# A change to a kernel

A Trainium2 kernel in raw Bass. Each change is traced through the code before it is run; then its result is given, and at the end why.

## The inputs

From the reference program:

~~~python
D_MODEL = 1024
BATCH = 1
SEQ = 512
DEPTH = 2
N_MIXERS = 2
CHUNK = 128
GMLP_WIDTH = D_MODEL
GMLP_GROUPS = 8
GMLP_GROUP_DIM = GMLP_WIDTH // GMLP_GROUPS
RWKV_HEAD = 64
RWKV_HEADS = D_MODEL // RWKV_HEAD
DECAY_LORA = 64
AAA_LORA = 64
MV_LORA = 32
GATE_LORA = 160
D_FF = 4 * D_MODEL
N_A = (DEPTH + 1) // 2
N_B = DEPTH // 2
N_VRES = max(N_B - 1, 0)
ALPHA = (2.0 * DEPTH) ** 0.25
BETA = (8.0 * DEPTH) ** -0.25
LN_EPS = 1e-5
GN_EPS = 64e-5
kernel_name = 'hybrid_gmlp_rwkv7_deepnorm_trunk'
~~~

The reference program's inputs, by name, type and shape:

~~~text
x: float32 [1, 512, 1024]
ln1_g: float32 [2, 1024]
ln1_b: float32 [2, 1024]
ln2_g: float32 [2, 1024]
ln2_b: float32 [2, 1024]
ffn_w1: float32 [2, 1024, 4096]
ffn_w2: float32 [2, 4096, 1024]
gm_w_in: float32 [1, 1024, 2048]
gm_vn_g: float32 [1, 1024]
gm_vn_b: float32 [1, 1024]
gm_ws: float32 [1, 8, 128, 128]
gm_bs: float32 [1, 8, 128]
gm_w_out: float32 [1, 1024, 1024]
rw_mu: float32 [1, 6, 1024]
rw_w_rkv: float32 [1, 3, 1024, 1024]
rw_w0: float32 [1, 1024]
rw_w1: float32 [1, 1024, 64]
rw_w2: float32 [1, 64, 1024]
rw_a0: float32 [1, 1024]
rw_a1: float32 [1, 1024, 64]
rw_a2: float32 [1, 64, 1024]
rw_g1: float32 [1, 1024, 160]
rw_g2: float32 [1, 160, 1024]
rw_k_k: float32 [1, 1024]
rw_k_a: float32 [1, 1024]
rw_r_k: float32 [1, 16, 64]
rw_gn_g: float32 [1, 1024]
rw_gn_b: float32 [1, 1024]
rw_w_o: float32 [1, 1024, 1024]
rw_v0: float32 [0, 1024]
rw_v1: float32 [0, 1024, 32]
rw_v2: float32 [0, 32, 1024]
~~~

## The kernel

This version passes the check below. Parts that the changes do not touch are left out, as marked.

~~~python
import math
from contextlib import ExitStack
import concourse.bass as bass
from concourse import mybir
P = 128
SLOTS = 4
LN_EPS = 1e-5
GN_EPS = 64e-5
BASE = 8
LEVELS = (8, 16)
Q = 32
ALU = mybir.AluOpType
ACT = mybir.ActivationFunctionType
AX = mybir.AxisListType
F32 = mybir.dt.float32
F32R = mybir.dt.float32r
class Tally:
    def __init__(self, sem):
        self.sem, self.n = sem, 0
    def inc(self, instruction):
        instruction.then_inc(self.sem, 1)
        self.n += 1
# ... lines 23 to 29 stand in the diff
        return 16 * (self.t + 1)
    def loaded_late(self):
        return 16 * (self.i // 3 + 1)
def trunk(nc, x, ln1_g, ln1_b, ln2_g, ln2_b, ffn_w1, ffn_w2, gm_w_in, gm_vn_g, gm_vn_b, gm_ws, gm_bs,
          gm_w_out, rw_mu, rw_w_rkv, rw_w0, rw_w1, rw_w2, rw_a0, rw_a1, rw_a2, rw_g1, rw_g2, rw_k_k,
          rw_k_a, rw_r_k, rw_gn_g, rw_gn_b, rw_w_o, out):
    _, S, D = x.shape
    depth, _, FF = ffn_w1.shape
    GROUPS = gm_ws.shape[1]
    TT, KT, FT = S // P, D // P, FF // P
    ALPHA = (2.0 * depth) ** 0.25
    HALF = D // 2
    HEADS, N = rw_r_k.shape[1:]
    LORA, GLORA = rw_w1.shape[2], rw_g1.shape[2]
    HH = HEADS // 2
    PAIRS = HH // 2
    DECAY = -math.exp(-0.5)
    MID = P // 2
    FAR = BASE - 1
    ROW_COLS = HH * FAR * FAR
# ... lines 50 to 63 left out
    row_products = [s[0] for s in stream if s[1] == "rows"]
    normed = ("gm_out", "down0", "rw_out", "down1")
    SLABS = sum(s[2] for s in stream)
    first_slab, first_act, at, act_at = {}, {}, 0, 0
    for name, kind, count, _ in stream:
        first_slab[name] = at
# ... lines 70 to 73 left out
    with ExitStack() as ctx:
# ... lines 75 to 84 left out
        place = {}
# ... lines 86 to 90 left out
        a_hi = sb("a_hi", [P, SLOTS, S], F32R)
        a_lo = sb("a_lo", [P, SLOTS, S], F32R)
# ... lines 93 to 111 left out
        cursor = [0, 0]
        def over(name, shape, dtype=F32):
            size = 4
            for n in shape[1:]:
                size *= n
            where, cursor[0] = cursor[0], cursor[0] + (size + 31) // 32 * 32
            assert cursor[0] <= cursor[1], name
            return sb(name, shape, dtype, at=where)
# ... lines 120 to 124 left out
        keep_block = over("keep_block", [P, P])
        keep_near = over("keep_near", [P, Q])
# ... lines 127 to 171 left out
        p_prev0, p_inv0, p_mid0 = (sb(name, [P, HALF], at=place["turned4"] + (PAIRS * 4 * P + m * HALF) * 4)
                                   for m, name in enumerate(("p_prev0", "p_inv0", "p_mid0")))
        kkn, scratch, k_gain = (over(name, [P, HALF]) for name in ("kkn", "scratch", "k_gain"))
        block_n = over("block_n", [P, HH, BASE])
# ... lines 176 to 179 left out
        cursor[:] = place["raw"] + D * 4, place["x_tok"]
# ... lines 181 to 197 stand in the diff
        spare_turned = sb("spare_turned", [P, 2, D], F32R, at=place["turned4"])
        spare_k_k = sb("spare_k_k", [P, D], F32R, at=place["k_k"])
# ... lines 200 to 216 left out
        bank = [ctx.enter_context(nc.psum_tensor(f"bank{b}", [P, S], F32)) for b in range(8)]
        raw_in = [sem(f"raw_in{j}") for j in range(SLOTS)]
        w_hi_ready, w_lo_ready, slab_used = sem("w_hi_ready"), sem("w_lo_ready"), sem("slab_used")
        a_hi_ready, a_lo_ready = sem("a_hi_ready"), sem("a_lo_ready")
        a_hi_begun, a_lo_begun = sem("a_hi_begun"), sem("a_lo_begun")
        tile_summed, half_summed, x_half = sem("tile_summed"), sem("half_summed"), sem("x_half")
# ... lines 223 to 241 left out
        bank_projected, proj_read = sem("bank_projected"), sem("proj_read")
        stage_out = [sem("stage_out0"), sem("stage_out1")]
# ... lines 244 to 247 left out
        cum_summed, lx_ready, exp_ready = sem("cum_summed"), sem("lx_ready"), sem("exp_ready")
        kk_scaled, kk_squared, ss_ready, norm_ready, k_ready = (
            sem("kk_scaled"), sem("kk_squared"), sem("ss_ready"), sem("norm_ready"), sem("k_ready"))
        tok_ready, rk_ready, turned_summed, turned_ready = sem("tok_ready"), sem("rk_ready"), sem("turned_summed"), sem("turned_ready")
        gram_summed, gram_ready, base_ready = sem("gram_summed"), sem("gram_ready"), sem("base_ready")
        spread_ready, replicated, base_linked = sem("spread_ready"), sem("replicated"), sem("base_linked")
        diag_ready, level_ready, level_summed, left_ready, level_grown, corner_ready, placed = (
            sem("diag_ready"), sem("level_ready"), sem("level_summed"), sem("left_ready"), sem("level_grown"),
            sem("corner_ready"), sem("placed"))
        passing_ready, k_linked, zeroed = sem("passing_ready"), sem("k_linked"), sem("zeroed")
# ... lines 258 to 268 left out
        STEPS = 2 * TT
        CUM, X_BANK, U_BANK, Y_BANK, LEVEL, ROWS = 4, 5, 6, 7, 0, 1
# ... lines 271 to 288 stand in the diff
        def _(sp):
            def load(name, source, i, j):
                n0 = first_slab[name]
                if n0 + j >= SLOTS or not isinstance(i, int) or i > 0:
                    sp.wait_ge(w_lo_ready, i * SLOTS + (n0 + j - SLOTS + 1))
# ... lines 294 to 306 left out
            for name, _, count, source in stream:
                if count == KT:
                    for i in range(count // SLOTS):
                        for j in range(SLOTS):
                            if (name, i, j) == ("v", 0, 1):
                                for t in range(TT):
                                    sp.dma_start(x_tok[:, t, :], x[0, t * P:(t + 1) * P, :]).then_inc(x_in[t], 16)
                            if (name, i, j) == ("rw_out", 0, 1):
                                for z in range(2):
                                    sp.wait_ge(stage_out[z], 16 * 2 * TT // 2)
                                for b in range(8):
# ... lines 318 to 332 stand in the diff
                                sp.wait_ge(y_summed, STEPS - 1)
                            load(name, source, i, j)
                        if (name, i) == ("v", 0):
                            sp.dma_start(ws_in[:], gm_ws[0].rearrange("g t s -> t g s")).then_inc(ws_arrived, 16)
                            sp.dma_start(mu_rows[:], rw_mu[0].rearrange("m (k p) -> (m k) p", p=P)).then_inc(mu_in, 16)
# ... lines 338 to 390 left out
        def _(pool):
# ... lines 392 to 448 left out
            def level_of(q, level):
# ... lines 450 to 456 stand in the diff
                pool.wait_ge(level_grown, q.nth(2, 2))
                if q.i >= 2:
# ... lines 459 to 474 stand in the diff
                    nc.gpsimd.tensor_tensor(now[:, KK, :], now[:, KK, :], k_gain[:], ALU.add).then_inc(k_ready, 1)
# ... lines 476 to 481 left out
            def bonus_terms(n):
# ... lines 483 to 494 left out
                def link(k, instruction):
                    instruction.then_inc(pool_linked, 1)
                    pool.wait_ge(pool_linked, s.nth(3, k))
# ... lines 498 to 506 left out
            def iteration(q, s, n, before):
# ... lines 508 to 513 left out
                if n and before:
                    pool.wait_ge(gram_ready, n.nth(HH, 1))
                if before:
                    finish(before)
# ... lines 518 to 530 stand in the diff
                if j < 2:
                    pool.wait_ge(tok_ready, 4 * STEPS)
                elif j == 2:
                    pool.wait_ge(y_summed, STEPS - 1)
# ... lines 535 to 544 left out
            low_groups(first_slab["rw_out"] // SLOTS + 2, SLABS // SLOTS)
        @block.scalar
        def _(act):
# ... lines 548 to 714 left out
            def square_kk(n):
                act.wait_ge(kk_scaled, n.nth(1, 1))
                nc.scalar.activation(scratch[:], kkn[:], ACT.Square).then_inc(kk_squared, 1)
            def norm_of(n):
                act.wait_ge(ss_ready, n.nth(1, 1))
                nc.scalar.activation(small[:, NORM, :], small[:, SQ, :], ACT.Sqrt).then_inc(norm_ready, 1)
# ... lines 721 to 737 stand in the diff
                act.wait_ge(a_hi_ready, first_act["key"] + 2)
                nc.scalar.activation(a_hi[:, k % SLOTS, :], mix[:, k % SLOTS, :], ACT.Copy).then_inc(a_hi_ready, 1)
# ... lines 740 to 747 left out
            for u, name in enumerate(products):
# ... lines 749 to 756 left out
# ... lines 757 to 783 stand in the diff
                    for z in range(2):
                        act.wait_ge(stage_out[z], 16 * 3 * TT // 2)
                act.wait_ge(x_summed, s.nth(1, 1))
                nc.scalar.activation(xs[TOP, :], bank[X_BANK][TOP, :], ACT.Copy).then_inc(chain_copied, 1)
            def copy_ua(s):
                act.wait_ge(ua_summed, s.nth(1, 1))
                nc.scalar.activation(us[TOP, :], bank[U_BANK][TOP, :], ACT.Copy).then_inc(chain_copied, 1)
            def copy_xb(s):
                act.wait_ge(x_carried, s.nth(1, 1))
                nc.scalar.activation(xs[BOTTOM, :], bank[X_BANK][BOTTOM, :], ACT.Copy).then_inc(chain_copied, 1)
            def copy_ub(s):
                act.wait_ge(ub_summed, s.nth(1, 1))
# ... lines 796 to 802 stand in the diff
# ... lines 803 to 809 left out
            def square_y(s):
                act.wait_ge(yc_ready, s.nth(1, 1))
                nc.scalar.activation(y_square[:], yc[:, s.i % 2, :], ACT.Square).then_inc(yq_ready, 1)
# ... lines 813 to 846 left out
            def std_y(s):
                act.wait_ge(yvar_ready, s.nth(1, 1))
# ... lines 849 to 872 stand in the diff
                    norm_of(n)
# ... lines 874 to 892 stand in the diff
                act.wait_ge(raw_in[j], 16 * (first_slab["rw_out"] // SLOTS + 1))
                act.wait_ge(y_summed, STEPS - 1)
                act.wait_ge(tok_ready, 4 * STEPS)
                act.wait_ge(rk_ready, STEPS)
                nc.scalar.activation(out_hi[j], raw[:, j, :], ACT.Copy).then_inc(w_hi_ready, 1)
# ... lines 898 to 949 left out
        def _(dve):
# ... lines 951 to 1165 left out
            def scale_kk(n):
                dve.wait_ge(early_in[n.half], n.loaded())
                nc.vector.tensor_tensor(kkn[:], early[:, n.half, KK, :], k_k[:, n.half * HALF:(n.half + 1) * HALF],
                                        ALU.mult).then_inc(kk_scaled, 1)
            def sum_kk(n):
                dve.wait_ge(kk_squared, n.nth(1, 1))
                nc.vector.tensor_reduce(small[:, SQ, :], by_head(scratch[:]), AX.X, ALU.add).then_inc(ss_ready, 1)
            def decay_before(n):
                dve.wait_ge(cum_summed, n.nth(1, 1))
                nc.vector.scalar_tensor_tensor(exponents(n)[0][:], early[:, n.half, SIG, :], -DECAY, bank[decay_banks(n)[0]][:],
                                               ALU.mult, ALU.add).then_inc(lx_ready, 1)
            def normalise_kk(n):
                dve.wait_ge(norm_ready, n.nth(1, 1))
                prep_link(n, 1, nc.vector.tensor_scalar(small[:, NORM, :], small[:, NORM, :], 1e-12, None, ALU.max))
                prep_link(n, 2, nc.vector.reciprocal(small[:, RNORM, :], small[:, NORM, :]))
                prep_link(n, 3, nc.vector.tensor_tensor(by_head(kkn[:]), by_head(kkn[:]), per_head(RNORM), ALU.mult))
            def scale_b(n):
                prep_link(n, 4, nc.vector.scalar_tensor_tensor(scratch[:], kkn[:], -1.0, early[:, n.half, AA, :],
                                                               ALU.mult, ALU.mult))
# ... lines 1185 to 1204 stand in the diff
                if n.i >= 4:
                    dve.wait_ge(late_used, n.i - 3)
                nc.vector.tensor_reduce(small[:, BONUS + n.i % 4, :], by_head(rk[:]), AX.X, ALU.add
                                        ).then_inc(bonus_ready, 1)
            def state_decay(s):
                if s.i + 2 >= STEPS:
                    return
                dve.wait_ge(exp_ready, 4 * (s.i + 2) + 1)
                if s.i:
                    dve.wait_ge(start_ready, s.i)
                nc.vector.tensor_tensor(passing[:], decays[:, s.i % 3, :, 1], decays[:, (s.i + 2) % 3, :, 0],
                                        ALU.mult).then_inc(passing_ready, 1)
            def centre_y(s):
# ... lines 1218 to 1237 left out
            def all_heads(mask):
                return mask[:].unsqueeze(1).broadcast_to([P, HH, Q])
            LINKS = 1 + 2 * (BASE - 1) + 2
# ... lines 1241 to 1248 stand in the diff
                    nc.vector.tensor_tensor(gram[:, n.half, h:h + 3:2, 2 * g:2 * g + 2, :],
                                            bank[gram_banks(n, g)[b]][:].rearrange("p (e a t) -> p e a t", e=2, a=2),
                                            keep_before[:].unsqueeze(1).broadcast_to([P, 2, 2, P]),
# ... lines 1252 to 1261 stand in the diff
            def invert_blocks(q):
                dve.wait_ge(replicated, q.nth(1, 1))
                block_rows = bank[ROWS][:, 0:ROW_COLS].rearrange("p (j h c) -> p h j c", j=FAR, h=HH)
                for c in range(1, BASE):
                    link(q, 2 * c + 1, nc.vector.tensor_tensor(terms[:, :, c, 0:c], block_inv[:, :, 0:c],
                                                               block_rows[:, :, 0:c, c - 1], ALU.mult))
                    link(q, 2 * c + 2, nc.vector.tensor_reduce(block_inv[:, :, c:c + 1], terms[:, :, c, 0:c + 1],
                                                               AX.X, ALU.add))
                if q.i:
# ... lines 1271 to 1296 stand in the diff
                    variance_y(before)
                sum_bonus(q)
# ... lines 1299 to 1302 left out
                    rstd_y(before)
# ... lines 1304 to 1318 stand in the diff
            first_step, last_step = Step(0), Step(STEPS - 1)
            scale_kk(first_step)
# ... lines 1321 to 1328 left out
            for c in range(BASE):
                here = select[:, c:c + 1].broadcast_to([P, HH])
# ... lines 1331 to 1339 stand in the diff
                dve.wait_ge(*ready)
# ... lines 1341 to 1387 left out
        def _(pe):
# ... lines 1389 to 1391 left out
            def row_tile(j, t, start, stop, hi=None, lo=None):
# ... lines 1393 to 1399 left out
            def half_tile(j, t, h, stop, left=(a_hi, a_lo)):
                tok, col = slice(t * P, (t + 1) * P), slice(h * HALF, (h + 1) * HALF)
                hi, lo = left
                nc.tensor.matmul(bank[2 * t + h][:], hi[:, j, tok], w_hi[:, j, col], start=False, stop=False)
# ... lines 1404 to 1410 stand in the diff
                    pe.wait_ge(w_lo_ready, i * SLOTS + (n0 + j + 1))
                    pe.wait_ge(a_hi_ready, i * SLOTS + (m0 + j + 1))
                    pe.wait_ge(a_lo_ready, i * SLOTS + (m0 + j + 1))
                def group(i, start):
                    for j in range(SLOTS):
# ... lines 1416 to 1420 left out
                        last.then_inc(slab_used, 1)
                if not begun:
                    group(0, True)
# ... lines 1424 to 1429 stand in the diff
                        for j in range(SLOTS):
# ... lines 1431 to 1453 left out
                    for j in range(SLOTS):
                        if t == 0:
                            arrived(count // SLOTS - 1, j)
# ... lines 1457 to 1464 stand in the diff
                    for t in range(2, TT):
# ... lines 1466 to 1612 left out
            def log_decays(n):
# ... lines 1614 to 1621 stand in the diff
                for p in range(PAIRS):
                    last = nc.tensor.matmul(bank[halves_bank][:, 2 * p:2 * p + 2], sig[:, p * P:(p + 1) * P],
                                            halves[:], start=True, stop=True)
                last.then_inc(cum_summed, 1)
            def turn_ab(n):
# ... lines 1627 to 1633 left out
            def turn_rk(n):
                pe.wait_ge(tok_ready, n.nth(4, 4))
                for p in range(PAIRS):
                    c = slice(p * P, (p + 1) * P)
# ... lines 1638 to 1649 stand in the diff
                            pe.wait_ge(yc_ready, n.i - 1)
                        elif not g:
                            pe.wait_ge(turned_ready, n.nth(PAIRS, max(b, p) + 1))
# ... lines 1653 to 1659 left out
            first_step = Step(0)
            def within_value(t, j):
                if (t, j) == (1, 0):
# ... lines 1663 to 1677 stand in the diff
                else:
# ... lines 1679 to 1690 stand in the diff
                    for m in range(P // Q):
                        last = nc.tensor.matmul(out[quadrant(m), h * Q:(h + 1) * Q], a[quadrant(m), h, :],
                                                b[quadrant(m), h, :], start=True, stop=True)
                return last
            def level_left(q, level):
                if level == 0:
                    pe.wait_ge(base_ready, q.nth(1, 1))
                    pe.wait_ge(corner_ready, q.nth(2, 0))
                    if q.i + 1 < STEPS:
                        pe.wait_ge(exp_ready, 4 * (q.i + 1) + 1)
# ... lines 1701 to 1724 stand in the diff
            def x_product(s):
# ... lines 1726 to 1739 left out
            def u_top(s):
# ... lines 1741 to 1749 left out
            def x_carry(s):
                pe.wait_ge(chain_copied, s.nth(4, 2))
                for h in range(HH):
                    last = nc.tensor.matmul(head(bank[X_BANK], h)[BOTTOM, :], gram[TOP, s.half, h, B_A, BOTTOM],
                                            head(us, h)[TOP, :], start=False, stop=True, skip_group_check=True)
                last.then_inc(x_carried, 1)
            def u_bottom(s):
                pe.wait_ge(chain_copied, s.nth(4, 3))
                for h in range(HH):
                    last = nc.tensor.matmul(head(bank[U_BANK], h)[BOTTOM, :], inverse[BOTTOM, s.half, h, :],
                                            head(xs, h)[BOTTOM, :], start=True, stop=True)
                last.then_inc(ub_summed, 1)
# ... lines 1762 to 1790 left out
            def y_rest(s):
                pe.wait_ge(chain_copied, s.nth(4, 4))
                for h in range(HH):
                    last = nc.tensor.matmul(head(bank[Y_BANK], h), gram[:, s.half, h, B_R, :], head(us, h), start=False,
                                            stop=True, skip_group_check=True)
                last.then_inc(y_summed, 1)
            def turn_y(t, h):
# ... lines 1798 to 1800 left out
                for k in range(4):
                    last = nc.tensor.transpose(bank[TURN_BANK[2 * t + h]][:, k * P:(k + 1) * P],
# ... lines 1803 to 1834 stand in the diff
                corner_left(q)
                if n:
                    turn_rk(n)
                corner_right(q)
# ... lines 1839 to 1845 stand in the diff
            turn_y(2, 1)
# ... lines 1847 to 1898 left out
~~~

## The check

Each version is built for the chip and then run in the instruction-level simulator with its race detector on. The run must end, and the outputs must be finite and agree with the reference within bounds. A version can fail by a data race, a semaphore race, a deadlock, NaN or inf, wrong values, a read of memory that it has not written, or a refusal by the build. The simulator fills memory that was never written with NaN and refuses most reads of bytes that still belong to an earlier tile. The race detector takes semaphore waits and drains, with what follows from them, as order. Queue order serves between TensorE's matmuls and transposes, except in the row-tile case below; on another engine it does not order a compute instruction's write after an earlier compute instruction's read, whatever the distance. It also counts as data races, when nothing orders them, two engines on one PSUM bank and 32-partition quadrant, reads included; two matmuls from different row tiles of one tiling mode into one bank and quadrant; and two Pool instructions in which different Q7 cores both read or both write the same 16 partitions, the cores being counted from each operand's start partition. A wait on an engine's compute instruction covers its earlier compute instructions. Most reads of SBUF or PSUM bytes last written under another tensor's name are refused, padding included.

## Change 1, to the kernel above

~~~diff
--- before.py
+++ after.py
@@ -23,7 +23,7 @@
         return self.n
 class Step:
     def __init__(self, i):
-        self.i, self.t, self.half = i, i // 2, i % 2
+        self.i, self.t, self.half, self.later = i, i // 2, i % 2, min(i, 1)
     def nth(self, per_step, k):
         return self.i * per_step + k
     def loaded(self):
@@ -181,17 +181,25 @@
         gram = over("gram", [P, 2, HH, 4, P])
         B_A, B_R, K_A, K_R = range(4)
         inverse = over("inverse", [P, 2, HH, 2 * Q])
-        diag, in_block, grown, grown_t, left = (over(name, [P, HH, Q]) for name in
-                                                ("diag", "in_block", "grown", "grown_t", "left"))
-        level_m = [over(f"level_m{b}", [P, HH, Q]) for b in LEVELS]
+        later = {name: over(name, [P, HH, Q]) for name in ("diag", "in_block", "grown", "grown_t", "left")}
+        later_m = [over(f"level_m{b}", [P, HH, Q]) for b in LEVELS]
+        cursor[0] = place["a_hi"]
         rk = over("rk", [P, HALF])
-        spread = over("spread", [P, ROW_COLS])
         p_mid, p_inv, p_prev = (over(name, [P, HALF]) for name in ("p_mid", "p_inv", "p_prev"))
+        assert cursor[0] == place["a_lo"]
         k_rest = over("k_rest", [P, D])
+        later["spread"] = over("spread", [P, ROW_COLS])
         bonus_v = over("bonus_v", [P, HALF])
         assert cursor[0] <= cursor[1] - TT * D * 4
         cursor[0] = cursor[1] - TT * D * 4
         y_tok = over("y_tok", [P, TT, D])
+        cursor[:] = place["y_tok"], place["y_tok"] + TT * D * 4
+        first = {name: over(f"first_{name}", [P, HH, Q]) for name in ("diag", "in_block", "grown", "grown_t", "left")}
+        first_m = [over(f"first_level_m{b}", [P, HH, Q]) for b in LEVELS]
+        first["spread"] = over("first_spread", [P, ROW_COLS])
+        diag, in_block, grown, grown_t, left, spread = (
+            (first[name], later[name]) for name in ("diag", "in_block", "grown", "grown_t", "left", "spread"))
+        level_m = (first_m, later_m)
         yT = sb("yT", [P, KT, S], at=place["tok_ar"])
         spare = sb("spare", [P, 4, D], F32R, at=place["early"])
         spare_kk = sb("spare_kk", [P, D], F32R, at=place["kkn"])
@@ -271,18 +279,23 @@
         GRAM = (2, 3, 5, 6)
         K_GRAM = (CUM, Y_BANK, 2, 3)
         def gram_banks(n, g=0):
-            return (K_GRAM if g else GRAM) if n.i else (0, 1, 2, 3)
+            if n.i == 0:
+                return (2, 3, 2, 3) if g else (0, 1, 2, 3)
+            return K_GRAM if g else GRAM
         def decay_banks(n):
             return (CUM, LEVEL) if n.i else (0, 1)
         def exponents(n):
-            return (p_prev, p_inv, p_mid) if n.i else (p_prev0, p_inv0, p_mid0)
+            return (p_prev, p_inv, p_mid) if n.i > 1 else (p_prev0, p_inv0, p_mid0)
+        def exp_done(n):
+            prev, inv, mid = (4, 2, 3) if n.i == 1 else (2, 3, 4)
+            return n.nth(4, prev), n.nth(4, inv), n.nth(4, mid)
         WA_BANK, G_BANK = (0, 0, 4, 4), (4, 6, 0, 2)
         TURN_BANK = (2, 2, 3, 3, 4, 4, 6, 7)
         def quadrant(m):
             return slice(Q * m, Q * (m + 1))
         def steps(iteration):
-            for i in range(STEPS):
-                iteration(Step(i), Step(i - 1) if i else None, Step(i + 1) if i + 1 < STEPS else None,
+            for i in range(1, STEPS):
+                iteration(Step(i), Step(i - 1), Step(i + 1) if i + 1 < STEPS else None,
                           Step(i - 2) if i > 1 else None)
         block = ctx.enter_context(nc.Block())
         @block.sync
@@ -318,15 +331,18 @@
                                     sp.wait_ge(low_out[b], 32 if b < 4 else 16)
                                 load_early(0, 0)
                                 load_early(0, 1)
-                                for z in range(2):
-                                    sp.wait_ge(stage_out[z], 16 * 3 * TT // 2)
                                 for step in range(3):
+                                    if step % 2 == 0:
+                                        sp.wait_ge(stage_out[step // 2], 16 * (2 * TT // 2 + 1))
                                     load_late(step)
                                 for step in range(2, STEPS + 2):
                                     if step < STEPS:
                                         sp.wait_ge(tok_ready, 4 * (step - 1))
                                         sp.wait_ge(rk_ready, step - 1)
                                         load_early(step // 2, step % 2)
+                                    if step == 5:
+                                        for z in range(2):
+                                            sp.wait_ge(stage_out[z], 16 * 3 * TT // 2)
                                     if step > 4:
                                         sp.wait_ge(late_used, step - 4)
                                         load_late(step - 2)
@@ -450,7 +466,7 @@
                 pool.wait_ge(spread_ready, q.nth(1, 1))
                 if q.i:
                     pool.wait_ge(level_summed, q.nth(6, 0) - 6 + 2 * level + 1)
-                nc.gpsimd.tensor_tensor(level_m[level][:], diag[:],
+                nc.gpsimd.tensor_tensor(level_m[q.later][level][:], diag[q.later][:],
                                         keep_level[level][:].unsqueeze(1).broadcast_to([P, HH, Q]), ALU.mult
                                         ).then_inc(level_ready, 1)
             def place_diagonal(q):
@@ -459,16 +475,16 @@
                     pool.wait_ge(ub_summed, q.i - 1)
                 for m in range(P // Q):
                     nc.gpsimd.tensor_copy(inverse[quadrant(m), q.half, :, Q * (m % 2):Q * (m % 2 + 1)],
-                                          grown[quadrant(m), :, :]).then_inc(placed, 1)
+                                          grown[q.later][quadrant(m), :, :]).then_inc(placed, 1)
                 pool.wait_ge(placed, q.nth(4, 4))
             def scale_k(n):
                 now, gain = early[:, n.half], k_a[:, n.half * HALF:(n.half + 1) * HALF]
                 def link(k, instruction):
                     instruction.then_inc(k_linked, 1)
-                    pool.wait_ge(k_linked, n.nth(2, k) + (1 if n.i else 0))
+                    pool.wait_ge(k_linked, n.nth(2, k) + min(n.i, 2))
                 pool.wait_ge(early_in[n.half], n.loaded())
                 link(1, nc.gpsimd.tensor_tensor(k_gain[:], now[:, AA, :], gain, ALU.mult))
-                if n.i == 0:
+                if n.i < 2:
                     link(2, nc.gpsimd.tensor_tensor(k_gain[:], k_gain[:], gain, ALU.subtract))
                     pool.wait_ge(kk_scaled, n.nth(1, 1))
                     link(3, nc.gpsimd.tensor_tensor(k_gain[:], k_gain[:], now[:, KK, :], ALU.mult))
@@ -518,13 +534,20 @@
             pool.wait_ge(a_lo_ready, first_act["value"] + KT)
             scale_k(Step(0))
             then(nc.gpsimd.memset(start[:], 0.0))
-            pool.wait_ge(slab_used, first_slab["rw_out"])
+            pool.wait_ge(tok_ready, 4)
+            scale_k(Step(1))
+            pool.wait_ge(slab_used, first_slab["rw_out"] - 3)
+            bonus_terms(Step(0))
+            pool.wait_ge(slab_used, first_slab["rw_out"] - 2)
             then(nc.gpsimd.memset(inverse[:], 0.0))
             nc.gpsimd.tensor_scalar(k_rest[:], k_a[:], -1.0, 1.0, ALU.mult, ALU.add).then_inc(zeroed, 1)
             pool.wait_ge(zeroed, 1)
+            for level in range(len(LEVELS)):
+                level_of(Step(0), level)
+            bonus_terms(Step(1))
+            place_diagonal(Step(0))
             for z in range(2):
                 pool.wait_ge(stage_out[z], 16 * 3 * TT // 2)
-            bonus_terms(Step(0))
             steps(iteration)
             def low_out(j):
                 pool.wait_ge(w_hi_ready, first_slab["rw_out"] + j + 1)
@@ -721,17 +744,31 @@
             def decays_of(n):
                 prev, inv, mid = exponents(n)
                 cum, halves_bank = decay_banks(n)
-                act.wait_ge(lx_ready, n.nth(1, 1))
+                act.wait_ge(cum_summed, n.nth(1, 1))
                 nc.scalar.activation(decays[:, n.i % 3], bank[halves_bank][:, 0:2 * PAIRS].rearrange("p (a b) -> p a b", b=2),
                                      ACT.Exp).then_inc(exp_ready, 1)
-                nc.scalar.activation(prev[:], prev[:], ACT.Exp).then_inc(exp_ready, 1)
+                def exp_prev():
+                    act.wait_ge(lx_ready, n.nth(1, 1))
+                    nc.scalar.activation(prev[:], prev[:], ACT.Exp).then_inc(exp_ready, 1)
+                if n.i != 1:
+                    exp_prev()
                 nc.scalar.activation(inv[:], bank[cum][:], ACT.Exp, scale=-1.0).then_inc(exp_ready, 1)
                 nc.scalar.activation(mid[:], bank[cum][:], ACT.Exp).then_inc(exp_ready, 1)
+                if n.i == 1:
+                    exp_prev()
             def turned_pairs(n):
                 for p in range(PAIRS):
                     act.wait_ge(turned_summed, n.nth(PAIRS, p + 1))
                     nc.scalar.activation(turned4[:, n.half, p].rearrange("p a t -> p (a t)"), bank[gram_banks(n)[p]][:],
                                          ACT.Copy).then_inc(turned_ready, 1)
+            def copy_diagonal(q):
+                act.wait_ge(gram_ready, q.nth(HH, PAIRS))
+                if q.i:
+                    act.wait_ge(level_ready, q.nth(2, 0))
+                    act.wait_ge(spread_ready, q.nth(1, 0))
+                for m in range(P // Q):
+                    nc.scalar.activation(diag[q.later][quadrant(m), :, :], gram[quadrant(m), q.half, :, B_A, quadrant(m)], ACT.Copy
+                                         ).then_inc(diag_ready, 1)
             products = ("key", "receptance", "value")
             def left_operand(u, k):
                 act.wait_ge(x_mixed, u * KT + k + 1)
@@ -757,27 +794,25 @@
                 if name == "value":
                     square_kk(Step(0))
                     norm_of(Step(0))
-                for t in range(TT):
-                    if t < TT - 1:
+                for t in range(TT - 1 if name == "value" else TT):
+                    if name == "value" and t == 2:
+                        pass
+                    elif t < TT - 1:
                         act.wait_ge(tile_summed, row_products.index(name) * (TT - 1) + t + 1)
                     else:
                         if name != "value":
                             next_weights(name, KT)
                             left_operand(u + 1, 0)
                         act.wait_ge(slab_used, n0 + KT)
+                    if name == "value" and t == 2:
+                        turned_pairs(Step(0))
+                        square_kk(Step(1))
+                        norm_of(Step(1))
+                        copy_diagonal(Step(0))
+                        act.wait_ge(tile_summed, row_products.index(name) * (TT - 1) + t + 1)
                     projected(u, t)
                     if name == "value" and t == 0:
                         decays_of(Step(0))
-                    if name == "value" and t == 2:
-                        turned_pairs(Step(0))
-            def copy_diagonal(q):
-                act.wait_ge(gram_ready, q.nth(HH, PAIRS))
-                if q.i:
-                    act.wait_ge(level_ready, q.nth(2, 0))
-                    act.wait_ge(spread_ready, q.nth(1, 0))
-                for m in range(P // Q):
-                    nc.scalar.activation(diag[quadrant(m), :, :], gram[quadrant(m), q.half, :, B_A, quadrant(m)], ACT.Copy
-                                         ).then_inc(diag_ready, 1)
             TOP, BOTTOM = slice(0, MID), slice(MID, P)
             def copy_xa(s):
                 if s.i == 0:
@@ -796,7 +831,7 @@
                 nc.scalar.activation(us[BOTTOM, :], bank[U_BANK][BOTTOM, :], ACT.Copy).then_inc(chain_copied, 1)
             def copy_left(q, level):
                 act.wait_ge(level_summed, q.nth(6, 2 * level + 1))
-                nc.scalar.activation(left[:].rearrange("p h c -> p (h c)"), bank[LEVEL][:, 0:HH * Q], ACT.Copy
+                nc.scalar.activation(left[q.later][:].rearrange("p h c -> p (h c)"), bank[LEVEL][:, 0:HH * Q], ACT.Copy
                                      ).then_inc(left_ready, 1)
             def copy_corner(q):
                 act.wait_ge(level_summed, q.nth(6, 6))
@@ -849,24 +884,20 @@
                 nc.scalar.activation(small[:, YSTD, :], small[:, YVAR, :], ACT.Sqrt).then_inc(ystd_ready, 1)
             def iteration(q, s, n, before):
                 copy_diagonal(q)
-                if s:
-                    copy_xa(s)
+                copy_xa(s)
                 if n:
                     square_kk(n)
                 if before:
                     scale_bonus(before)
-                if s:
-                    copy_ua(s)
+                copy_ua(s)
                 if n:
                     decays_of(n)
                 else:
                     for t in range(TT - 1):
                         turned_y(t, 0)
-                if s:
-                    copy_xb(s)
+                copy_xb(s)
                 copy_left(q, 0)
-                if s:
-                    copy_ub(s)
+                copy_ub(s)
                 if before:
                     std_y(before)
                 if n:
@@ -874,19 +905,24 @@
                 copy_left(q, 1)
                 if before:
                     scale_y(before)
-                if s:
-                    pass_state(s, range(0, PAIRS - 1))
+                pass_state(s, range(0, PAIRS - 1))
                 copy_left(q, 2)
-                if s:
-                    pass_state(s, range(PAIRS - 1, PAIRS))
+                pass_state(s, range(PAIRS - 1, PAIRS))
                 if n:
                     turned_pairs(n)
                 else:
                     for t in range(TT - 2):
                         turned_y(t, 1)
                 copy_corner(q)
-                if s:
-                    square_y(s)
+                square_y(s)
+            decays_of(Step(1))
+            copy_left(Step(0), 0)
+            act.wait_ge(slab_used, first_slab["rw_out"])
+            projected(2, TT - 1)
+            copy_left(Step(0), 1)
+            copy_left(Step(0), 2)
+            turned_pairs(Step(1))
+            copy_corner(Step(0))
             steps(iteration)
             last_step = Step(STEPS - 1)
             def round_out(j):
@@ -1185,20 +1221,21 @@
             def decay_ab(n):
                 if n.i:
                     dve.wait_ge(turned_summed, n.nth(PAIRS, 0))
-                dve.wait_ge(exp_ready, n.nth(4, 2))
+                prev_done, inv_done, _ = exp_done(n)
+                dve.wait_ge(exp_ready, prev_done)
                 nc.vector.tensor_tensor(tok_ar[:, A_, :], kkn[:], exponents(n)[0][:], ALU.mult).then_inc(tok_ready, 1)
-                dve.wait_ge(exp_ready, n.nth(4, 3))
+                dve.wait_ge(exp_ready, inv_done)
                 if n.i >= 3:
                     dve.wait_ge(s_summed, n.i - 2)
                 nc.vector.tensor_tensor(tok_bk[:, n.i % 3, 0, :], scratch[:], exponents(n)[1][:], ALU.mult).then_inc(tok_ready, 1)
             def decay_k(n):
                 now = early[:, n.half]
                 dve.wait_ge(k_ready, n.nth(1, 1))
-                dve.wait_ge(exp_ready, n.nth(4, 3))
+                dve.wait_ge(exp_ready, exp_done(n)[1])
                 nc.vector.tensor_tensor(tok_bk[:, n.i % 3, 1, :], now[:, KK, :], exponents(n)[1][:], ALU.mult).then_inc(tok_ready, 1)
             def decay_r(n):
                 now = early[:, n.half]
-                dve.wait_ge(exp_ready, n.nth(4, 4))
+                dve.wait_ge(exp_ready, exp_done(n)[2])
                 nc.vector.tensor_tensor(tok_ar[:, R_, :], now[:, RR, :], exponents(n)[2][:], ALU.mult).then_inc(tok_ready, 1)
             def sum_bonus(n):
                 dve.wait_ge(rk_ready, n.nth(1, 1))
@@ -1241,8 +1278,8 @@
             def link(q, k, instruction):
                 instruction.then_inc(base_linked, 1)
                 dve.wait_ge(base_linked, q.nth(LINKS + len(LEVELS), k))
-            def mask_grams(n, g):
-                for b in range(PAIRS):
+            def mask_grams(n, g, blocks=range(PAIRS)):
+                for b in blocks:
                     k = g * PAIRS + b
                     h = b // 2 * 4 + b % 2
                     dve.wait_ge(gram_summed, n.nth(HH, k + 1))
@@ -1252,10 +1289,10 @@
                                             ALU.mult).then_inc(gram_ready, 1)
             def spread_rows(q):
                 dve.wait_ge(diag_ready, q.nth(4, 4))
-                link(q, 1, nc.vector.tensor_tensor(in_block[:], diag[:], all_heads(keep_near), ALU.mult))
+                link(q, 1, nc.vector.tensor_tensor(in_block[q.later][:], diag[q.later][:], all_heads(keep_near), ALU.mult))
                 link(q, 2, nc.vector.tensor_reduce(
-                    block_n[:], in_block[:].rearrange("p h (m c) -> p h c m", c=BASE), AX.X, ALU.add))
-                nc.vector.tensor_tensor(spread[:].rearrange("p (j h c) -> p j h c", j=FAR, h=HH),
+                    block_n[:], in_block[q.later][:].rearrange("p h (m c) -> p h c m", c=BASE), AX.X, ALU.add))
+                nc.vector.tensor_tensor(spread[q.later][:].rearrange("p (j h c) -> p j h c", j=FAR, h=HH),
                                         block_n[:, :, 1:].unsqueeze(1).broadcast_to([P, FAR, HH, FAR]),
                                         select[:, 0:FAR].unsqueeze(2).unsqueeze(3).broadcast_to([P, FAR, HH, FAR]),
                                         ALU.mult).then_inc(spread_ready, 1)
@@ -1271,26 +1308,23 @@
                     dve.wait_ge(level_summed, q.nth(6, 0))
                     dve.wait_ge(placed, q.nth(4, 0))
                 link(q, LINKS, nc.vector.tensor_tensor(
-                    grown[:].rearrange("p h (m c) -> p h m c", c=BASE),
+                    grown[q.later][:].rearrange("p h (m c) -> p h m c", c=BASE),
                     block_inv[:].unsqueeze(2).broadcast_to([P, HH, Q // BASE, BASE]),
                     keep_near[:].rearrange("p (m c) -> p m c", c=BASE).unsqueeze(1).broadcast_to([P, HH, Q // BASE, BASE]),
                     ALU.mult))
-                nc.vector.transpose(grown_t[:].rearrange("p h c -> p (h c)"), grown[:].rearrange("p h c -> p (h c)")
+                nc.vector.transpose(grown_t[q.later][:].rearrange("p h c -> p (h c)"), grown[q.later][:].rearrange("p h c -> p (h c)")
                                     ).then_inc(base_ready, 1)
             def grow(q, level):
                 dve.wait_ge(level_summed, q.nth(6, 2 * level + 2))
-                flat = grown[:].rearrange("p h c -> p (h c)")
+                flat = grown[q.later][:].rearrange("p h c -> p (h c)")
                 link(q, LINKS + level + 1, nc.vector.tensor_tensor(flat, bank[LEVEL][:, HH * Q:], flat, ALU.add))
-                nc.vector.transpose(grown_t[:].rearrange("p h c -> p (h c)"), flat).then_inc(level_grown, 1)
+                nc.vector.transpose(grown_t[q.later][:].rearrange("p h c -> p (h c)"), flat).then_inc(level_grown, 1)
             def iteration(q, s, n, before):
                 spread_rows(q)
                 if n:
                     scale_kk(n)
-                if n and s:
                     decay_before(n)
                 invert_blocks(q)
-                if n and not s:
-                    decay_before(n)
                 if n:
                     sum_kk(n)
                 if before:
@@ -1304,15 +1338,13 @@
                 if n:
                     scale_b(n)
                     decay_ab(n)
-                if s:
-                    state_decay(s)
+                state_decay(s)
                 if n:
                     decay_k(n)
                 grow(q, 1)
                 if n:
                     decay_r(n)
-                if s:
-                    centre_y(s)
+                centre_y(s)
                 if n:
                     mask_grams(n, 0)
                     mask_grams(n, 1)
@@ -1331,9 +1363,25 @@
                 then(nc.vector.tensor_copy(terms[:, :, c, c], here))
                 if c == 0:
                     then(nc.vector.tensor_copy(block_inv[:, :, 0], here))
+            second_step = Step(1)
+            scale_kk(second_step)
+            sum_kk(second_step)
             mask_grams(first_step, 0)
-            dve.wait_ge(slab_used, first_slab["rw_out"])
-            mask_grams(first_step, 1)
+            normalise_kk(second_step)
+            scale_b(second_step)
+            spread_rows(first_step)
+            mask_grams(first_step, 1, (0, 1))
+            invert_blocks(first_step)
+            decay_before(second_step)
+            mask_grams(first_step, 1, (2, 3))
+            sum_bonus(first_step)
+            grow(first_step, 0)
+            decay_ab(second_step)
+            decay_k(second_step)
+            grow(first_step, 1)
+            decay_r(second_step)
+            mask_grams(second_step, 0)
+            mask_grams(second_step, 1)
             steps(iteration)
             def low_part(k, tokens, ready, done):
                 hi, lo = (a_hi, a_lo) if k < SLOTS else (late_hi, late_lo)
@@ -1404,7 +1452,7 @@
                 nc.tensor.matmul(bank[2 * t + h][:], hi[:, j, tok], w_lo[:, j, col], start=False, stop=False)
                 return nc.tensor.matmul(bank[2 * t + h][:], lo[:, j, tok], w_hi[:, j, col], start=False, stop=stop)
             def row_product(name, count, turning=None, bank_free=None, split_turns=False,
-                            first_tiles=range(TT), begun=False, between=None):
+                            first_tiles=range(TT), begun=False, order=None, between=None):
                 n0, m0 = first_slab[name], first_act[name]
                 def arrived(i, j):
                     pe.wait_ge(w_hi_ready, i * SLOTS + (n0 + j + 1))
@@ -1424,6 +1472,17 @@
                 if count > 2 * SLOTS:
                     with pe.Fori(1, count // SLOTS - 1) as i:
                         group(i, False)
+                if order is not None:
+                    for j in range(SLOTS):
+                        arrived(count // SLOTS - 1, j)
+                    for t, j in order:
+                        last = row_tile(j, t, False, j == SLOTS - 1)
+                        if t == TT - 1:
+                            last.then_inc(slab_used, 1)
+                        elif j == SLOTS - 1:
+                            last.then_inc(tile_summed, 1)
+                        between(t, j)
+                    return
                 left = (late_hi, late_lo) if begun else (a_hi, a_lo)
                 for t in range(TT):
                     if begun and t == 0:
@@ -1457,8 +1516,6 @@
                         last = row_tile(j, t, False, j == SLOTS - 1)
                         if t == TT - 1:
                             last.then_inc(slab_used, 1)
-                        if between is not None:
-                            between(t, j)
                     if t < TT - 1:
                         last.then_inc(tile_summed, 1)
                 if turning is not None and not split_turns:
@@ -1614,8 +1671,11 @@
                 sig = early[:, n.half, SIG, :]
                 cum, halves_bank = decay_banks(n)
                 pe.wait_ge(early_in[n.half], n.loaded())
-                if n.i:
-                    pe.wait_ge(gram_ready, n.nth(HH, 0) - (HH - 5 if n.i > 1 else 0))
+                if n.i > 1:
+                    pe.wait_ge(gram_ready, n.nth(HH, 0) - (HH - 5))
+                elif n.i:
+                    pe.wait_ge(gram_ready, PAIRS)
+                    pe.wait_ge(proj_read, 8 * 4 + 6)
                 nc.tensor.matmul(bank[cum][:], cumulate[:], sig, start=True, stop=True)
                 if n.i:
                     pe.wait_ge(corner_ready, 2 * (n.i - 1))
@@ -1638,12 +1698,12 @@
                     for a, source in ((R_, tok_ar[:, R_, c]), (K_, tok_bk[:, n.i % 3, 1, c])):
                         last = nc.tensor.transpose(bank[gram_banks(n)[p]][:, a * P:(a + 1) * P], source, ident[:])
                     last.then_inc(turned_summed, 1)
-            def interactions(n, g):
-                for p in range(PAIRS):
+            def interactions(n, g, pairs=range(PAIRS)):
+                for p in pairs:
                     for e in range(2):
                         b = p // 2 * 2 + e
                         if g and not n.i:
-                            pe.wait_ge(gram_ready, b + 1)
+                            pe.wait_ge(gram_ready, b + 3)
                         elif g and b >= 2:
                             pe.wait_ge(gram_ready, n.nth(HH, b - 1))
                         elif g and b == 1 and n.i >= 2:
@@ -1663,15 +1723,16 @@
                     pe.wait_ge(masks_ready, 1)
                     pe.wait_ge(proj_read, 8 * 4 + 2)
                     log_decays(first_step)
-                if (t, j) == (2, 1):
+                if (t, j) == (2, 0):
                     pe.wait_ge(proj_read, 8 * 4 + 4)
                     turn_ab(first_step)
+                    turn_rk(first_step)
+                if (t, j) == (2, 1):
+                    interactions(first_step, 0)
                 if (t, j) == (2, 3):
-                    turn_rk(first_step)
-                if (t, j) == (3, 1):
-                    interactions(first_step, 0)
-                if (t, j) == (3, 3):
-                    interactions(first_step, 1)
+                    interactions(first_step, 1, (0, 1))
+            value_order = [(t, j) for t in range(2) for j in range(SLOTS)]
+            value_order += [(2, 0), (3, 0), (2, 1), (2, 2), (2, 3), (3, 1)]
             def low_rank_read(t):
                 if t < 2:
                     pe.wait_ge(g_read, 4 + 2 * t + 2)
@@ -1679,12 +1740,12 @@
                     pe.wait_ge(proj_read, 4 * TT)
             for u, name in enumerate(("key", "receptance", "value")):
                 row_product(name, KT, None, (lambda t: pe.wait_ge(proj_read, 8 * (u + 1) + 2 * t + 2)) if u else low_rank_read,
-                            between=within_value if name == "value" else None)
+                            order=value_order if name == "value" else None, between=within_value)
             def replicate(q):
                 pe.wait_ge(spread_ready, q.nth(1, 1))
                 if q.i >= 2:
                     pe.wait_ge(start_ready, q.i - 1)
-                nc.tensor.matmul(bank[ROWS][:, 0:ROW_COLS], keep_block[:], spread[:], start=True, stop=True
+                nc.tensor.matmul(bank[ROWS][:, 0:ROW_COLS], keep_block[:], spread[q.later][:], start=True, stop=True
                                  ).then_inc(replicated, 1)
             def small_blocks(out, a, b):
                 for h in range(HH):
@@ -1701,24 +1762,24 @@
                 else:
                     pe.wait_ge(level_grown, q.nth(2, level))
                 pe.wait_ge(level_ready, q.nth(2, level + 1))
-                small_blocks(bank[LEVEL][:, 0:HH * Q], level_m[level], grown_t).then_inc(level_summed, 1)
+                small_blocks(bank[LEVEL][:, 0:HH * Q], level_m[q.later][level], grown_t[q.later]).then_inc(level_summed, 1)
             def level_right(q, level):
                 pe.wait_ge(left_ready, q.nth(3, level + 1))
-                small_blocks(bank[LEVEL][:, HH * Q:], left, grown).then_inc(level_summed, 1)
+                small_blocks(bank[LEVEL][:, HH * Q:], left[q.later], grown[q.later]).then_inc(level_summed, 1)
             def corner_left(q):
                 pe.wait_ge(level_grown, q.nth(2, 2))
                 for h in range(HH):
                     for m in (0, 2):
                         last = nc.tensor.matmul(bank[LEVEL][quadrant(m + 1), h * Q:(h + 1) * Q],
                                                 gram[quadrant(m), q.half, h, B_A, quadrant(m + 1)],
-                                                grown_t[quadrant(m), h, :], start=True, stop=True)
+                                                grown_t[q.later][quadrant(m), h, :], start=True, stop=True)
                 last.then_inc(level_summed, 1)
             def corner_right(q):
                 pe.wait_ge(left_ready, q.nth(3, 3))
                 for h in range(HH):
                     for m in (0, 2):
                         last = nc.tensor.matmul(bank[LEVEL][quadrant(m), (HH + h) * Q:(HH + h + 1) * Q],
-                                                left[quadrant(m + 1), h, :], grown[quadrant(m + 1), h, :],
+                                                left[q.later][quadrant(m + 1), h, :], grown[q.later][quadrant(m + 1), h, :],
                                                 start=True, stop=True)
                 last.then_inc(level_summed, 1)
             TOP, BOTTOM = slice(0, MID), slice(MID, P)
@@ -1803,32 +1864,25 @@
                                                y_tok[:, t, (4 * h + k) * P:(4 * h + k + 1) * P], ident[:])
                 last.then_inc(y_turned[h], 1)
             def iteration(q, s, n, before):
-                if s:
-                    x_product(s)
-                if n and s:
+                x_product(s)
+                if n:
                     log_decays(n)
                 replicate(q)
-                if n and not s:
-                    log_decays(n)
-                if s:
-                    u_top(s)
-                    if not n:
-                        for t in range(TT - 1):
-                            turn_y(t, 0)
-                    y_known(s)
-                    x_carry(s)
+                u_top(s)
+                if not n:
+                    for t in range(TT - 1):
+                        turn_y(t, 0)
+                y_known(s)
+                x_carry(s)
                 level_left(q, 0)
-                if s:
-                    u_bottom(s)
+                u_bottom(s)
                 level_right(q, 0)
-                if s:
-                    state_change(s)
+                state_change(s)
                 if not n:
                     for t in range(TT - 2):
                         turn_y(t, 1)
                 level_left(q, 1)
-                if s:
-                    y_rest(s)
+                y_rest(s)
                 level_right(q, 1)
                 if n:
                     turn_ab(n)
@@ -1839,7 +1893,28 @@
                 if n:
                     interactions(n, 0)
                     interactions(n, 1)
-            pe.wait_ge(proj_read, 8 * 5 - 2)
+            def last_value(j, h):
+                last = half_tile(j, TT - 1, h, j == SLOTS - 1)
+                if h:
+                    last.then_inc(slab_used, 1)
+            second_step = Step(1)
+            replicate(first_step)
+            log_decays(second_step)
+            last_value(2, 0)
+            interactions(first_step, 1, (2, 3))
+            last_value(2, 1)
+            last_value(3, 0)
+            level_left(first_step, 0)
+            last_value(3, 1)
+            level_right(first_step, 0)
+            level_left(first_step, 1)
+            level_right(first_step, 1)
+            turn_ab(second_step)
+            corner_left(first_step)
+            turn_rk(second_step)
+            corner_right(first_step)
+            interactions(second_step, 0)
+            interactions(second_step, 1)
             steps(iteration)
             last_step = Step(STEPS - 1)
             x_product(last_step)
~~~

### Trace

1. The hunks in order.
   - `Step` gains `later = min(i, 1)`.
   - The layout splits `diag`, `in_block`, `grown`, `grown_t`, `left`, `spread` and `level_m` into a first set (over `y_tok`) and a later set. `rk` and the `p_*` tensors go to `a_hi`. `k_rest`, later `spread` and `bonus_v` go to `a_lo`.
   - `gram_banks(0, 1)` becomes (2, 3, 2, 3). `exponents` uses the `p_*0` set for steps 0 and 1. `exp_done` is new. `steps` starts at 1.
   - SP: `load_late` waits for single `stage_out` counts.
   - Pool: indexing, `k_linked` counts, and a prologue for steps 0 and 1.
   - ScalarE: `decays_of` is reordered, `copy_diagonal` moves, and a prologue is added.
   - VectorE: `exp_done` waits, `mask_grams` block ranges, and a prologue.
   - TensorE: `order` in `row_product`, new waits in `log_decays`, split `interactions`, and `last_value`.

2. Space and overlay. `rk` plus three `p_*` tensors of 512 floats take 4 * 2048 = 8192 bytes, the size of `a_hi` (4 * 512 * 4), so the assert against `place["a_lo"]` fits if the two tensors are adjacent. In `a_lo`, 4096 + 1568 + 2048 = 7712 of 8192 bytes are used. The first set takes 7 * 1024 + 1568 = 8736 bytes of the 16384 in `y_tok`.

3. Are the `a_hi` slots free when `rk` is written? `value_order` puts (3, 0) before (2, 1). Group 0 gives four `slab_used` increments and (3, 0) one more, so `first_slab["rw_out"] - 3` of Pool's wait means that slot 0 has been read by all four tiles. `- 2` means that (3, 1) is done too, before `k_rest` is written over `a_lo` slots 0 and 1. TensorE matmuls complete in program order, so the counts hold.

4. `k_linked`. Step 0 makes 3 increments. Step 1 waits 2 + 1 + 1 = 4, then 5 and 6. Step 2 waits 4 + 1 + 2 = 7. The constants agree.

5. Gram banks of step 0. Group 0 fills banks 0 to 3. `interactions(first_step, 1, (0, 1))` waits for `gram_ready` 3 and 4, which free banks 2 and 3. The pairs (2, 3) wait for 5 and 6, so `mask_grams(first_step, 1, (0, 1))` has read them. `replicate` writes bank 1 after `spread_ready`, which follows `gram_ready` 4 through `diag_ready`.

6. Is there a deadlock in the prologue? ScalarE runs `turned_pairs(0)`, `square_kk(1)`, `norm_of(1)`, `copy_diagonal(0)`, `projected(2, 2)`, `decays_of(1)`, `copy_left(0, 0)`. VectorE runs `scale_kk`, `sum_kk`, `mask_grams(first_step, 0)`, `normalise_kk`, `scale_b`, `spread_rows`. `sum_kk` needs `kk_squared` 2, which needs `turned_pairs(0)`, which needs step 0's tokens from before. TensorE's `log_decays(second_step)` needs `proj_read` 38, i.e. tile 2, summed at (2, 3) ahead of it. `level_left(first_step, 0)` needs `exp_ready` 5, the first activation of `decays_of(1)`. No cycle appears in the printed lines.

7. `exp_ready` counts for step 1. ScalarE now issues decays (5), inv (6), mid (7), prev (8). `exp_done` gives prev 4 + 4 = 8, inv 4 + 2 = 6, mid 4 + 3 = 7. The counts match the order. `turned_pairs(1)` overwrites the `p_*0` bytes in half 1 of `turned4`, but `turn_rk` waits for `tok_ready` 8, after the last reader `decay_r`.

8. What went with the removed wait in `decays_of`? Formerly `act.wait_ge(lx_ready, n.nth(1, 1))` stood before all four activations. It also kept ScalarE off bank `cum` until VectorE's `decay_before` had read that bank. Now the opening wait is `act.wait_ge(cum_summed, n.nth(1, 1))`, and `lx_ready` is waited for only inside `exp_prev`. For `n.i != 1`, `exp_prev` comes before inv and mid, so the old order on `cum` survives.

9. For `n.i == 1`, `decay_banks` gives (4, 0). ScalarE waits for `cum_summed` 2, reads bank 0, then runs `nc.scalar.activation(inv[:], bank[cum][:], ...)` and the mid activation, both reading all of bank 4. Only then does it wait for `lx_ready` 2. VectorE's `decay_before(second_step)` waits for the same `cum_summed` 2 and its `scalar_tensor_tensor` reads `bank[decay_banks(n)[0]]`, also all of bank 4.

10. Does an earlier VectorE wait imply that inv and mid are finished? Before it on that queue stand `spread_rows` (`diag_ready` 4), `mask_grams(first_step, 1, (0, 1))` (`gram_summed` up to 6) and `invert_blocks` (`replicated` 1). ScalarE's `diag_ready` increments come before `decays_of(1)`. `replicate` precedes `log_decays(second_step)` on TensorE. None rests on `exp_ready` 6 or 7; VectorE's first such wait is in `decay_ab(second_step)`, later.

11. Conversely, does ScalarE wait for `decay_before` before inv? Its waits ahead of inv include `kk_scaled` 2, `ss_ready` 2 and `gram_ready` 4, all raised by VectorE ahead of `decay_before(second_step)`, then `tile_summed`, whatever `projected` holds (its lines are left out), and `cum_summed` 2. `decay_before` can itself start only after that same `cum_summed` 2, and ScalarE has no later wait before inv and mid. Neither side is ordered. The Trainium skill's PSUM page states that two engines on one bank and 32-partition quadrant collide, ScalarE reads against VectorE reads included, and the check counts reads likewise.

12. Remaining places. `load_late(0)` waits for `stage_out[0]` at 80, which is two products of two tiles plus value tile 0. Where `late` lies is left out, so an overlap there cannot be judged. `mask_grams(second_step, ...)` writes gram half 1 only after `interactions(second_step, ...)`, which follow every `last_value` on TensorE.

13. Weighing. Slot reuse, counts and queue order hold in the printed lines. The unordered reads of bank 4 by ScalarE (inv, mid of step 1) and VectorE (`decay_before` of step 1) share all four quadrants and have no wait between them on any schedule. The race detector is expected to report them in the prologue, ahead of any value check.

Verdict before the run: it fails with a data race (chance of passing: 5 in 100).

### Result

The version failed with a data race.

~~~text
PsumBankConflict: PSUM bank conflict (core 0): DVE READ(bank4) and the earlier Activation READ(bank4) both use PSUM bank 4, partitions 0-31, and nothing orders them: the earlier instruction is Activation instruction #358 and engine DVE is only synchronized with Activation instructions through #354.
Prior Instruction I-1828 : ACT Activation out=[dt.float32@p_mid0_120_set:[[512, 128], [1, 512]]] in=[dt.float32@bank4_set:[[512, 128], [1, 512]], 0, 1, 0] func=ActivationFunctionType.Exp  update:S[exp_ready]++1
Current Instruction I-3475 : DVE TensorScalarPtr wait:S[cum_summed]>=2 out=[dt.float32@p_prev0_118_set:[[512, 128], [1, 512]]] in=[dt.float32@early_113_set+2048:[[4096, 128], [1, 512]], 0.6065306597126334, dt.float32@bank4_set:[[512, 128], [1, 512]]] op0=AluOpType.mult reverse0=False op1=AluOpType.add reverse1=False apply_transpose=False is_tensor_scalar_addr=False is_scalar_tensor_tensor=True is_tensor_tensor_scan=False negate_second_output=False  update:S[lx_ready]++1
~~~

## Trying a fix

Steps 9 to 11 found this: Activation #358, writing `p_mid0`, is step 1's mid read of bank 4; the DVE instruction is `decay_before(second_step)`, waiting for `cum_summed` 2 and synchronized only through #354. Waiting for `exp_ready` 7 orders inv and mid first, keeping the change's order.

~~~diff
--- before.py
+++ after.py
@@ -1208,4 +1208,6 @@
                 nc.vector.tensor_reduce(small[:, SQ, :], by_head(scratch[:]), AX.X, ALU.add).then_inc(ss_ready, 1)
             def decay_before(n):
+                if n.i == 1:
+                    dve.wait_ge(exp_ready, exp_done(n)[2])
                 dve.wait_ge(cum_summed, n.nth(1, 1))
                 nc.vector.scalar_tensor_tensor(exponents(n)[0][:], early[:, n.half, SIG, :], -DECAY, bank[decay_banks(n)[0]][:],
~~~

`exp_done` gives 7 for mid of step 1, so both ScalarE reads of bank 4 end before the VectorE read. ScalarE waits for `lx_ready` 2 only after mid, so the new wait closes no cycle in the printed lines. Later prologue faults may have been hidden, above all where `late`, `stage_out` or the bytes under `y_tok` meet left-out lines. That leaves moderate doubt. Chance of passing: 72 in 100.

The patched version passed the check.

The run confirms that waiting for `exp_ready` 7 orders both ScalarE reads of bank 4 before VectorE's read; the patched version was not run on a chip. The patch cures the fault and keeps the change's order of inv, mid and prev. It gives up the overlap of `decay_before(second_step)` with those two activations. A `lx_ready` wait before inv would also order the pair, but would again hold inv and mid until `decay_before(second_step)` is done, which the change had removed. Where `late` lies stays unseen.

## Why change 1 failed

The rule that decides the case is in the check and on the Trainium skill's PSUM page: two engines on one bank and 32-partition quadrant collide, reads included. Before the change, the opening `lx_ready` wait of `decays_of` put `decay_before` ahead of inv and mid. That page reports ScalarE reads against VectorE reads raising `PSUM_COLLISION` with mostly wrong data, so a run on a chip is harmed whenever the two reads overlap. This kernel was not run on one.

The trace in hindsight. Steps 8 to 11 decided it, and they hold: step 8 noticed what the moved `lx_ready` wait had protected, step 9 named both readers of bank 4, and steps 10 and 11 looked for an order in either direction and found none. The recounts of `k_linked` (4, 5, 6, then 7), `exp_ready` (5 to 8), the 8736 bytes and the `stage_out` count of 80 agree with the code. Step 11 leaves open the left-out lines of `projected`, and step 12 leaves the place of `late` open. The patched version keeps the change's `load_late` waits, and the check raised nothing there. The trace named no second fault, and the run showed none.

To carry over. When a wait is moved past some of the instructions it used to precede, list for each of them the other engine's accesses that the wait had put ahead of it. Count two engines' reads of one PSUM bank and quadrant among them.
